# A change to a kernel

A Trainium2 kernel in raw Bass. Each change is traced through the code before it is run; then its result is given, and at the end why.

## The inputs

From the reference program:

~~~python
D_MODEL = 1024
BATCH = 1
SEQ = 256
DEPTH = 2
N_HEADS = 8
HEAD_DIM = 64
V_HEAD_DIM = 2 * HEAD_DIM
ATTN_QK_W = N_HEADS * 2 * HEAD_DIM
ATTN_V_W = N_HEADS * V_HEAD_DIM
Q_BLOCK = 128
CONV_W = 1024
CONV_K = 3
NUM_BUCKETS = 32
MAX_DISTANCE = 128
FF_DENSE = 2816
N_EXPERTS = 8
TOP_K = 2
FF_EXPERT = 3584
RMS_EPS = 1e-6
IN_W = 2 * ATTN_QK_W + ATTN_V_W + 3 * CONV_W + 2 * D_MODEL
N_DENSE_LAYERS = (DEPTH + 1) // 2
N_MOE_LAYERS = DEPTH // 2
kernel_name = "hybrid_diffattn_shortconv_moe_trunk"
_drawn_inputs = setup_inputs
def setup_inputs(seed: int = 0) -> dict:
    key = jax.random.key(seed)
    ks = jax.random.split(key, 17)
    f32 = jnp.float32
    nrm = lambda k, shape, s: (jax.random.normal(k, shape, f32) * s)
    x = jax.random.normal(ks[0], (BATCH, SEQ, D_MODEL), f32)
    rel_bias = nrm(ks[1], (NUM_BUCKETS, N_HEADS), 0.5)
    mix_norm_g = 1.0 + nrm(ks[2], (DEPTH, D_MODEL), 0.02)
    w_in = nrm(ks[3], (DEPTH, D_MODEL, IN_W), D_MODEL ** -0.5)
    lam_qk = nrm(ks[4], (DEPTH, 4, HEAD_DIM), 0.1)
    subln_g = 1.0 + nrm(ks[5], (DEPTH, V_HEAD_DIM), 0.02)
    conv_w = nrm(ks[6], (DEPTH, CONV_K, CONV_W), CONV_K ** -0.5)
    w_o_attn = nrm(ks[7], (DEPTH, ATTN_V_W, D_MODEL), ATTN_V_W ** -0.5)
    w_o_conv = nrm(ks[8], (DEPTH, CONV_W, D_MODEL), CONV_W ** -0.5)
    w_o = nrm(ks[9], (DEPTH, D_MODEL, D_MODEL), D_MODEL ** -0.5)
    ffn_norm_g = 1.0 + nrm(ks[10], (DEPTH, D_MODEL), 0.02)
    dense_w_gate_up = nrm(ks[11], (N_DENSE_LAYERS, D_MODEL, 2 * FF_DENSE), D_MODEL ** -0.5)
    dense_w_down = nrm(ks[12], (N_DENSE_LAYERS, FF_DENSE, D_MODEL), FF_DENSE ** -0.5)
    router_w = nrm(ks[13], (N_MOE_LAYERS, D_MODEL, N_EXPERTS), D_MODEL ** -0.5)
    expert_w_gate_up = nrm(ks[14], (N_MOE_LAYERS, N_EXPERTS, D_MODEL, 2 * FF_EXPERT), D_MODEL ** -0.5)
    expert_w_down = nrm(ks[15], (N_MOE_LAYERS, N_EXPERTS, FF_EXPERT, D_MODEL), FF_EXPERT ** -0.5)
    final_norm_g = 1.0 + nrm(ks[16], (D_MODEL,), 0.02)
    return {"x": x, "rel_bias": rel_bias, "mix_norm_g": mix_norm_g, "w_in": w_in,
            "lam_qk": lam_qk, "subln_g": subln_g, "conv_w": conv_w,
            "w_o_attn": w_o_attn, "w_o_conv": w_o_conv, "w_o": w_o,
            "ffn_norm_g": ffn_norm_g, "dense_w_gate_up": dense_w_gate_up,
            "dense_w_down": dense_w_down, "router_w": router_w,
            "expert_w_gate_up": expert_w_gate_up, "expert_w_down": expert_w_down,
            "final_norm_g": final_norm_g}
def setup_inputs(seed=0):
    import zlib
    import numpy as np
    out = dict(_drawn_inputs(seed))
    spreads = {}
    factors = {}
    for name, (base, spread) in spreads.items():
        noise = np.random.default_rng([zlib.crc32(name.encode()), seed]).standard_normal(out[name].shape)
        drawn = base * np.exp(spread * noise) if base else spread * noise
        out[name] = __import__('jax').numpy.asarray(drawn.astype(out[name].dtype))
    for name, factor in factors.items():
        out[name] = (out[name] * factor).astype(out[name].dtype)
    return out
~~~

## The kernel

This version passes the check below. Parts that the changes do not touch are left out, as marked.

~~~python
import math
from contextlib import ExitStack
import concourse.bass as bass
from concourse import mybir
P = 128
F32 = mybir.dt.float32
F32R = mybir.dt.float32r
I32 = mybir.dt.int32
ALU = mybir.AluOpType
ACT = mybir.ActivationFunctionType
AX = mybir.AxisListType.X
D = 1024
SEQ = 256
TT = SEQ // P
# ... lines 15 to 22 left out
EXPERTS = 8
CHUNK = 512
# ... lines 25 to 30 left out
SLOTS = 4
COLS = EXPERTS + 2 * SLOTS
# ... lines 33 to 41 left out
LEAD = 3
BODY_STEP = LEAD + 2 * (MSTEPS - LEAD)
# ... lines 44 to 77 left out
    uses, last, at, before_it = {b: 0 for b in (4, 5, 6, 7)}, {}, {}, {}
# ... lines 79 to 92 left out
def build(nc, x, rel_bias, mix_norm_g, lam_qk, subln_g, conv_w, ffn_norm_g, router_w, final_norm_g,
          mix_slabs, dense_slabs, expert_slabs, bucket_of, out):
    lines = nc.dram_tensor("bias_lines", (HEADS, P, LINE), F32, kind="Internal").ap()
    with ExitStack() as ctx:
        def sb(name, shape, dt=F32):
            return ctx.enter_context(nc.sbuf_tensor(name, shape, dt))
        def sem(name):
            return ctx.enter_context(nc.semaphore(name))
# ... lines 101 to 103 left out
        X = sb("X", [P, TT, D])
# ... lines 105 to 115 left out
        with ExitStack() as trunk:
            def shared(name, shape, dt=F32):
                return trunk.enter_context(nc.sbuf_tensor(name, shape, dt))
# ... lines 119 to 130 left out
        before = sb("before", [P, P])
# ... lines 132 to 159 left out
        first = sb("first", [P, TT, EXPERTS])
# ... lines 161 to 165 left out
        narrow = sb("narrow", [P, EXPERTS])
# ... lines 167 to 172 left out
        gates = sb("gates", [P, TT, EXPERTS])
        src = sb("src", [P, 5, 2 * EXPERTS])
        seats = sb("seats", [P, 2 * TT, COLS + 2])
        next_seats = sb("next_seats", [P, TT])
        ctl = sb("ctl", [P, 1 + COLS])
        ctl_i = sb("ctl_i", [P, 1 + COLS], I32)
# ... lines 179 to 219 left out
        col_no = squares[:, :, :].rearrange("p t e -> p (t e)")[:, 0:COLS * 2 * EXPERTS].rearrange(
            "p (c e) -> p c e", c=COLS)
        wins, draws = beats[:, 0, :, :], ties[:, 0, :, :]
        terms = rows[:, CHUNK:CHUNK + 2 * COLS * 2 * EXPERTS].rearrange("p (r c e) -> p r c e", r=2, c=COLS)
# ... lines 224 to 252 left out
        cT_hi_ready, cT_lo_ready = sem("cT_hi_ready"), sem("cT_lo_ready")
        sig_ready, mT_hi_ready, mT_lo_ready = sem("sig_ready"), sem("mT_hi_ready"), sem("mT_lo_ready")
        d_silu, d_rows, d_turn, d_hi, d_lo = sem("d_silu"), sem("d_rows"), sem("d_turn"), sem("d_hi"), sem("d_lo")
        rtr_hi_ready, rtr_lo_ready = sem("rtr_hi_ready"), sem("rtr_lo_ready")
        logits_ps, gap_ready, gap_exp, mask_ready, place_ps = (
            sem("logits_ps"), sem("gap_ready"), sem("gap_exp"), sem("mask_ready"), sem("place_ps"))
# ... lines 259 to 264 stand in the diff
        def lo_turned(q, t, g):
            return 4 * q + 2 * t + g + 1
        def normed(q):
            return route_rows if q == 3 else hrow
        spread_ps, spread_ready = sem("spread_ps"), sem("spread_ready")
        gather_ps, xg_act, xg_dve = sem("gather_ps"), sem("xg_act"), sem("xg_dve")
# ... lines 271 to 273 left out
        col_ready, iota_ready = sem("col_ready"), sem("iota_ready")
# ... lines 275 to 289 left out
        def load_half(sp, n, src, cyc=0, slot_free=False):
            if n >= RAW and not slot_free:
                sp.wait_ge(lo_ready, n - RAW + 1 + RAW * cyc)
            sp.dma_start(w_raw[:, n % RAW, :], src).then_inc(landed[n % RAW], 16)
        def load_early(sp, n, src):
            sp.wait_ge(lo_ready, n - RAW + 1)
            sp.sem_inc(landed[n % RAW], 16)
            sp.dma_start(early_raw[n], src).then_inc(early_in[n], 16)
        def hi_slot_free(act, n, cyc, opening):
            if n < MOE0 or opening and n < MOE0 + 2:
                if n >= SPLIT:
                    act.wait_ge(half_used, n - SPLIT + 1 + RAW * cyc)
            elif opening and n == MOE0 + 2:
                job_in_bank(act, DEPTH - 1, ("turn_m", 1), 7)
            elif opening and n == MOE0 + 3:
                act.wait_ge(logits_ps, TT)
            elif opening and n == MOE0 + 4:
# ... lines 307 to 311 left out
        def split_hi(act, n, cyc=0):
            opening = is_opening(n, cyc)
            early = opening and n in early_raw
# ... lines 315 to 317 left out
            hi_slot_free(act, n, cyc, opening)
# ... lines 319 to 323 left out
        def split_lo(eng, n, cyc=0):
# ... lines 325 to 331 left out
        def product(pe, dst, hi, lo, whi, wlo, first, last):
            pe.matmul(dst, hi, whi, start=first, stop=False, skip_group_check=True)
# ... lines 334 to 384 left out
        def _(sp):
# ... lines 386 to 417 left out
                load_half(sp, MIX0[1] + s, mixer_source(1, s))
            def gate_up(e, m):
                return [one(expert_slabs, BLOCK_HALVES * e + 6 * m + i) for i in range(4)]
            def down_rows(e, m):
                return [one(expert_slabs, BLOCK_HALVES * e + 6 * m + 4 + i) for i in range(2)]
# ... lines 423 to 436 stand in the diff
            def expert_of(g):
                return sp.value_load(ctl_i[0:1, bass.ds(g + 1, 1)], min_val=0, max_val=EXPERTS - 1)
# ... lines 439 to 445 stand in the diff
                return gate[:2] + down_rows(before_it, m) + gate[2:]
            def body(j):
                ends = expert_of(2 * j + 1)
                for i in range(MSTEPS):
                    n = BODY_HALF + 12 * i
                    m = (i + MSTEPS - LEAD) % MSTEPS
                    if i == LEAD:
                        begins = expert_of(2 * j + 3)
                    load_all(n, gate_up(ends if i < LEAD else begins, m) +
                             down_rows(ends if i <= LEAD else begins, (m - 1) % MSTEPS), BODY_STEPS * j)
                    if i == 0:
                        e_w, ended = expert_of(2 * j + 2), expert_of(2 * j)
                    load_all(n + 6, wide_halves(e_w, i, e_w if i else ended, (i - 1) % MSTEPS), BODY_STEPS * j)
# ... lines 459 to 463 left out
            n, m = BODY_HALF, MSTEPS - LEAD
            load_all(n, gate_up(ends, m) + down_rows(ends, m - 1) + down_rows(ended, MSTEPS - 1) +
                     gate_up(ends, m + 1) + down_rows(ends, m) + gate_up(ends, m + 2) +
                     down_rows(ends, m + 1) + down_rows(ends, m + 2), BODY_STEPS * duos)
# ... lines 468 to 471 left out
        def _(pool):
# ... lines 473 to 486 left out
            def chain(ins):
                count[0] += 1
                ins.then_inc(pool_step, 1)
                pool.wait_ge(pool_step, count[0])
            for h in range(2):
                chain(pool.iota(src[:, 0, EXPERTS * h:EXPERTS * (h + 1)], pattern=[[1, EXPERTS]], base=0,
                                channel_multiplier=0, allow_small_or_imprecise_dtypes=True))
            v, t_, y = head_nw[0][:, :], head_nw[1][:, :], head_nwi[:, :].bitcast(F32)
            def head_norm(head):
                pool.wait_ge(o_ss, 2 * head + 2)
                chain(pool.tensor_scalar(v, head_ss[:, :], 1.0 / P, EPS, ALU.mult, ALU.add))
                chain(pool.tensor_scalar(head_nwi[:, :], v.bitcast(I32), -0.5, float(0x5F3759DF), ALU.mult, ALU.add))
                chain(pool.tensor_scalar(v, v, -0.5, None, ALU.mult))
                for _ in range(3):
                    chain(pool.tensor_tensor(t_, y, y, ALU.mult))
                    chain(pool.tensor_tensor(t_, t_, v, ALU.mult))
                    chain(pool.tensor_scalar(t_, t_, 1.5, None, ALU.add))
# ... lines 504 to 519 left out
            for c in range(COLS):
                pool.memset(col_no[:, c, :], float(c)).then_inc(const_ready, 1)
            pool.wait_ge(places_out, 1)
            chain(pool.tensor_copy(key[:, :], places[:, 2, :]))
            chain(pool.tensor_scalar(key[:, 0:1], key[:, 0:1], 4.0 * SEQ, None, ALU.add))
            square = [P, EXPERTS, EXPERTS]
            theirs, own = key[:, :].unsqueeze(1).to_broadcast(square), key[:, :].unsqueeze(2).to_broadcast(square)
# ... lines 527 to 529 left out
            chain(pool.tensor_scalar(wins[:, :, :], wins[:, :, :], 0.0, None, ALU.is_gt))
            chain(pool.tensor_tensor(wins[:, :, :], wins[:, :, :], draws[:, :, :], ALU.add))
            for n in (4, 2):
                chain(pool.tensor_tensor(wins[:, :, 0:n], wins[:, :, 0:n], wins[:, :, n:2 * n], ALU.add))
            chain(pool.tensor_tensor(order_of[:, :], wins[:, :, 0], wins[:, :, 1], ALU.add))
            chain(pool.tensor_scalar(narrow[:, :], order_of[:, :], WIDE - 0.5, None, ALU.is_gt))
# ... lines 536 to 541 stand in the diff
                act.wait_ge(conv_ps, 1)
                act.activation(convT[:, :, :, :].rearrange("p l w c -> p (l w c)"),
                               bank[4][:, LINE:LINE + DEPTH * 3 * KC], ACT.Copy).then_inc(conv_sb, 1)
                act.wait_ge(line_ps, 1)
                act.activation(bias[:, 0, :], bank[5][:, 0:LINE], ACT.Copy).then_inc(line_sb, 1)
                act.wait_ge(line_sb, 1)
                act.dma_start(lines.rearrange("h (r c) j -> (h r) c j", r=COPIES),
                              bias[:, 0, :].unsqueeze(1).to_broadcast([P, P // COPIES, LINE])).then_inc(line_out, 16)
# ... lines 550 to 729 left out
            def experts():
# ... lines 731 to 749 left out
                def take_y(b, at, first):
                    act.wait_ge(half_used, at)
                    act.wait_ge(scatter_ps, 4 * b)
                    for hf in range(2):
                        act.activation(y_hi[:, CHUNK * hf:CHUNK * (hf + 1)], bank[first + hf][:, :],
# ... lines 755 to 762 left out
                def gate_rest(at, bk=0):
                    act.wait_ge(half_used, at)
                    act.activation(gate_low, bank[bk][:, :], ACT.Copy).then_inc(low_ready, 1)
                def up_rest(at, bk=1):
                    act.wait_ge(half_used, at)
                    act.activation(up_low, bank[bk][:, :], ACT.Copy).then_inc(low_ready, 1)
# ... lines 769 to 778 left out
                                   ACT.Copy).then_inc(spread_ready, 1)
                def hi(c, *halves):
                    for i in halves:
                        split_hi(act, MOE0 + i, c)
                def pair_of_steps(i, j, n, cyc):
# ... lines 784 to 801 stand in the diff
                        take_y(2 * j + 2, at + 6, 6)
                    hi(cyc, n + 12)
                    if i == 2:
                        gathered_n(j + 1)
                    silu(s + 1, at + 8)
# ... lines 807 to 815 left out
                def opening_steps():
                    used = MOE0
                    silu(0, used + 2)
                    hi(0, 6, 7, 8, 9)
                    silu(1, used + 6)
                    turn_hi(0, 0)
                    hi(0, 10, 11, 12, 13)
                    spread_out(0, spread_w, 7)
# ... lines 824 to 832 stand in the diff
                    n, cyc = BODY_HALF, BODY_STEPS * j
                    s, v = BODY_STEP + BODY_STEPS * j, MSTEPS * j + MSTEPS - LEAD
                    at = MOE0 + n + RAW * cyc
                    hi(cyc, n + 6)
                    gate_rest(at + 2)
                    hi(cyc, n + 7)
                    turn_hi(s - 1, 0)
                    hi(cyc, n + 8)
                    up_rest(at + 4)
                    summed_silu(s, v)
                    hi(cyc, n + 9, n + 10, n + 11)
# ... lines 844 to 860 stand in the diff
                for i in range(2):
                    gathered(0, i, 6 + i)
                for i in (4, 5):
                    split_hi(act, MOE0 + i)
                opening_steps()
# ... lines 866 to 901 left out
        def _(dve):
            count = [0]
            def chain(ins):
                count[0] += 1
                ins.then_inc(dve_step, 1)
                dve.wait_ge(dve_step, count[0])
            def rsqrt_of(sums, scale):
                v, t, y = nw[0][:, :], nw[1][:, :], nwi[:, :].bitcast(F32)
                chain(dve.tensor_scalar(v, sums, scale, EPS, ALU.mult, ALU.add))
                chain(dve.tensor_scalar(nwi[:, :], v.bitcast(I32), -0.5, float(0x5F3759DF), ALU.mult, ALU.add))
                for i in range(3):
# ... lines 913 to 915 left out
                    chain(dve.scalar_tensor_tensor(out=last, in0=t, scalar=1.5, in1=y, op0=ALU.add, op1=ALU.mult))
# ... lines 917 to 933 left out
            def add_sums(q, t, hf):
# ... lines 935 to 940 left out
                dve.tensor_tensor(X[:, t, cols], X[:, t, cols], bank[b][:, :], ALU.add).then_inc(x_new, 1)
# ... lines 942 to 987 left out
            def mixer(layer):
                n0 = MIX0[layer]
                for s in range(MIX_HALVES + 1):
# ... lines 991 to 997 left out
                    for kind, i in jobs:
                        if kind == "scores":
                            for m in range(2):
# ... lines 1001 to 1003 left out
                                chain(dve.tensor_tensor(prob[:, m, :], bank[4 + m][:, 0:LINE], bias[:, i, :],
                                                        ALU.add))
                            chain(dve.tensor_reduce(nmax[:, 0:2], prob[:, :, 0:P], AX, ALU.max, negate=True))
                            dve.tensor_reduce(nmax[:, 2:4], prob[:, :, P:LINE], AX, ALU.max,
# ... lines 1008 to 1012 left out
                    for u in range(UNITS):
# ... lines 1014 to 1026 left out
                        if kind in ("q", "k"):
                            buf = kT if kind == "k" else qT
                            scales = rs_row.unsqueeze(1).to_broadcast([P, 2, SEQ])
# ... lines 1030 to 1051 left out
                        if kind == "attn":
# ... lines 1053 to 1057 left out
                            for t in range(TT):
                                dve.tensor_tensor(merged[:, t, cols], sig_attn[i][:, t], sig_conv[:, t, cols],
                                                  ALU.add).then_inc(merged_ready, 1)
# ... lines 1061 to 1069 left out
                    for kind, i in jobs:
                        head = HEADS * layer + i
                        if kind == "scores":
# ... lines 1073 to 1084 left out
                            for t, c0, c1 in ((0, 0, P), (1, P, LINE)):
                                dve.scalar_tensor_tensor(out=wgt[:, c0:c1], in0=prob[:, 1, c0:c1],
                                                         scalar=recip[:, 2 * t + 1:2 * t + 2], in1=wgt[:, c0:c1],
                                                         op0=ALU.mult, op1=ALU.add).then_inc(wgt_ready, 1)
# ... lines 1089 to 1093 left out
                        if kind == "turn_u":
# ... lines 1095 to 1097 left out
                            for tap in (1, 0):
                                for c in range(4):
                                    w = convT[:, layer, tap, 4 * i + c:4 * i + c + 1]
                                    src = uT[:, c, tap:tap + SEQ]
                                    ins = dve.scalar_tensor_tensor(out=yTv[:, c, :], in0=src, scalar=w,
                                                                   in1=yTv[:, c, :], op0=ALU.mult, op1=ALU.add)
# ... lines 1104 to 1108 left out
                            dve.tensor_tensor(yTv, yTv, rs_row.unsqueeze(1).to_broadcast([P, 4, SEQ]),
# ... lines 1110 to 1116 left out
            def dense():
                def gated(m):
                    for t in range(TT):
                        dve.wait_ge(d_silu, 2 * m + t + 1)
                        if t == 0:
                            dve.wait_ge(d_lo, m + 1)
                        dve.scalar_tensor_tensor(out=tok_c(rows)[:, t, 0:FFW], in0=bank[t][:, FFW:2 * FFW],
                                                 scalar=rs[:, t:t + 1], in1=tok_c(part)[:, t, 0:FFW],
                                                 op0=ALU.mult, op1=ALU.mult).then_inc(d_rows, 1)
# ... lines 1126 to 1131 left out
                gated(0)
                split_lo(dve, n0 + 3)
                def step(it, i, last=False):
# ... lines 1135 to 1141 left out
                    gated(m)
# ... lines 1143 to 1150 left out
            def route():
                square = [P, TT, EXPERTS, EXPERTS]
                dve.wait_ge(const_ready, 5)
                for t in range(TT):
# ... lines 1155 to 1157 left out
                    chain(dve.scalar_tensor_tensor(out=logits[:, t, :], in0=bank[t][:, 0:EXPERTS], scalar=rs[:, t:t + 1],
                                                   in1=logits[:, t, :], op0=ALU.mult, op1=ALU.add))
                row, col = logits[:, :, :].unsqueeze(2).to_broadcast(square), logits[:, :, :].unsqueeze(3).to_broadcast(square)
# ... lines 1161 to 1163 left out
                chain(dve.tensor_tensor(ties[:, :, :, :], ties[:, :, :, :],
                                        earlier[:, :, :].unsqueeze(1).to_broadcast(square), ALU.mult))
                chain(dve.tensor_tensor(beats[:, :, :, :], beats[:, :, :, :], ties[:, :, :, :], ALU.add))
                chain(dve.tensor_reduce(rank[:, :, :], beats[:, :, :, :], AX, ALU.add))
# ... lines 1168 to 1176 left out
                chain(dve.tensor_reduce(top[:, :, :], picked[:, :, :, :], AX, ALU.add))
# ... lines 1178 to 1181 left out
                dve.scalar_tensor_tensor(out=first[:, :, 0:1], in0=place[:, :, 0:1], scalar=float(P), in1=mask[:, :, 0:1],
                                         op0=ALU.is_lt, op1=ALU.mult).then_inc(first_ready, 1)
                dve.wait_ge(first_ready, 1)
                dve.scalar_tensor_tensor(out=seats[:, 0:TT, 0:1], in0=place[:, :, 0:1], scalar=1.0, in1=first[:, :, 0:1],
                                         op0=ALU.add, op1=ALU.mult).then_inc(seats_ready, 1)
                dve.wait_ge(seats_ready, 1)
                for t in range(TT):
                    dve.tensor_scalar(pick[:, t, :], iota_1[:, :], seats[:, t, 0:1], None,
                                      ALU.is_equal).then_inc(pick_ready, 1)
                split_lo(dve, MOE0 + 1)
            def route_gates():
                both = [P, 2, TT, EXPERTS]
                dve.wait_ge(gap_exp, 1)
                chain(dve.tensor_scalar(top[:, 1, :], gap[:, :], 1.0, None, ALU.add))
                chain(dve.reciprocal(top[:, 0, :], top[:, 1, :]))
                chain(dve.tensor_tensor(top[:, 1, :], gap[:, :], top[:, 0, :], ALU.mult))
                chain(dve.tensor_tensor(picked[:, :, :, :], chosen[:, :, :, :],
                                        top[:, :, :].unsqueeze(3).to_broadcast(both), ALU.mult))
                dve.tensor_tensor(gates[:, :, :], picked[:, 0, :, :], picked[:, 1, :, :],
                                  ALU.add).then_inc(gates_ready, 1)
                dve.wait_ge(gates_ready, 1)
                chain(dve.tensor_copy(seats[:, TT:2 * TT, 0:1], gates[:, :, 0:1]))
            def file_experts():
                dve.wait_ge(ranked, 1)
                square = [P, EXPERTS, EXPERTS]
                chain(dve.tensor_tensor(wins[:, :, :], earlier[:, :, :], over[:, :].unsqueeze(1).to_broadcast(square),
                                        ALU.mult))
                chain(dve.tensor_reduce(count_a[:, :], wins[:, :, :], AX, ALU.add))
                chain(dve.tensor_tensor(count_a[:, :], count_a[:, :], over[:, :], ALU.add))
                n_over = count_a[:, EXPERTS - 1:EXPERTS]
                chain(dve.tensor_scalar(ctl[:, 0:1], n_over, float(DUOS), None, ALU.add))
                chain(dve.tensor_scalar(count_b[:, :], count_a[:, :], 2.0, float(EXPERTS - 1), ALU.mult, ALU.add))
                chain(dve.tensor_tensor(count_b[:, :], count_b[:, :], over[:, :], ALU.mult))
                chain(dve.tensor_scalar(col_of[:, EXPERTS:2 * EXPERTS], count_b[:, :], 1.0, None, ALU.subtract))
                chain(dve.tensor_scalar(count_b[:, :], order_of[:, :], EXPERTS - 1.5, 2.0, ALU.is_gt, ALU.mult))
                chain(dve.tensor_scalar(order_of[:, :], order_of[:, :], 2.0, None, ALU.mult))
                chain(dve.scalar_tensor_tensor(out=count_b[:, :], in0=count_b[:, :], scalar=n_over, in1=order_of[:, :],
                                               op0=ALU.mult, op1=ALU.add))
                chain(dve.scalar_tensor_tensor(out=col_of[:, 0:EXPERTS], in0=narrow[:, :], scalar=float(1 - EXPERTS),
                                               in1=count_b[:, :], op0=ALU.mult, op1=ALU.add))
            def name_experts():
                dve.wait_ge(const_ready, 5 + COLS)
                chain(dve.tensor_tensor(col_no[:, :, :], col_no[:, :, :],
                                        col_of[:, :].unsqueeze(1).to_broadcast([P, COLS, 2 * EXPERTS]), ALU.subtract))
                chain(dve.tensor_scalar(col_no[:, :, :], col_no[:, :, :], 0.0, None, ALU.is_equal))
                chain(dve.tensor_tensor(terms[:, 0, :, :], src[:, 0, :].unsqueeze(1).to_broadcast([P, COLS, 2 * EXPERTS]),
                                        col_no[:, :, :], ALU.mult))
                chain(dve.tensor_reduce(ctl[:, 1:1 + COLS], terms[:, 0, :, :], AX, ALU.add))
                dve.tensor_copy(ctl_i[:, :], ctl[:, :]).then_inc(route_ready, 1)
            def seat_rows():
                each = [P, TT, EXPERTS]
                main, rest = src[:, 1:3, 0:EXPERTS], src[:, 1:3, EXPERTS:2 * EXPERTS]
                chain(dve.tensor_tensor(rest, places[:, 0:2, :], cap[:, :].unsqueeze(1).to_broadcast(each), ALU.subtract))
                chain(dve.scalar_tensor_tensor(out=within[:, :, :], in0=rest, scalar=0.0, in1=mask[:, :, :],
                                               op0=ALU.is_lt, op1=ALU.mult))
                chain(dve.scalar_tensor_tensor(out=main, in0=places[:, 0:2, :], scalar=1.0, in1=within[:, :, :],
                                               op0=ALU.add, op1=ALU.mult))
# ... lines 1239 to 1252 stand in the diff
                dve.scalar_tensor_tensor(out=iota_n[:, :], in0=upper[:, :], scalar=float(-NARROW), in1=iota_1[:, :],
                                         op0=ALU.mult, op1=ALU.add).then_inc(iota_ready, 1)
                dve.wait_ge(iota_ready, 1)
            def experts():
                for sm, n in ((e_rows, 1), (e_lo, 1), (y_hi_ready, 2), (scatter_ps, 4), (x_add, 4)):
                    dve.sem_inc(sm, n)
                dve.sem_inc(moe_init, 1)
# ... lines 1260 to 1265 stand in the diff
                    to, numbers = (pick_n, iota_n) if narrow_one else (pick, iota_1)
                    for t in range(TT):
                        dve.tensor_scalar(to[:, t, :], numbers[:, :], next_seats[:, t:t + 1], None,
                                          ALU.is_equal).then_inc(pick_ready, 1)
                def gathered(w, i, bk):
                    dve.wait_ge(xg_act, 2 * w + i + 1)
# ... lines 1272 to 1274 left out
                    dve.wait_ge(n_act, g + 1)
                    dve.tensor_tensor(xg_n[:, :, NARROW:P], bank[3][:, :].rearrange("p (k s) -> p k s", s=NARROW),
                                      xg_n[:, :, 0:NARROW], ALU.subtract).then_inc(n_dve, 1)
                def take_y(b, first):
                    for hf in range(2):
                        dve.wait_ge(y_hi_ready, 2 * b + hf + 1)
# ... lines 1281 to 1286 stand in the diff
                def add_to_rows(b, i, mine, banks, order=((0, 0), (0, 1), (1, 0), (1, 1))):
                    t, hf = order[i]
                    dve.wait_ge(scatter_ps, 4 * b + i + 1)
                    cols = slice(CHUNK * hf, CHUNK * (hf + 1))
                    dve.scalar_tensor_tensor(out=X[:, t, cols], in0=bank[banks[i]][:, :],
                                             scalar=gates_now[:, t, mine:mine + 1], in1=X[:, t, cols],
                                             op0=ALU.mult, op1=ALU.add).then_inc(x_add, 1)
# ... lines 1294 to 1301 left out
                def gated(s, at):
                    dve.wait_ge(half_used, at)
                    product_rows(s)
# ... lines 1305 to 1314 left out
                def lo(c, *halves):
                    for i in halves:
                        split_lo(dve, MOE0 + i, c)
                def pair_of_steps(i, j, n, cyc):
                    s, v = BODY_STEP + BODY_STEPS * j + 2 * i, MSTEPS * j + MSTEPS - LEAD + i
                    at = MOE0 + n + RAW * cyc
                    opening = isinstance(j, int) and j < 0
                    ended, after = i == LEAD and not opening, i == LEAD + 1 and not opening
# ... lines 1323 to 1330 left out
                    if i == 1:
                        keep_gates(j)
# ... lines 1333 to 1358 left out
                    gated(s + 1, at + 12)
# ... lines 1360 to 1363 left out
                        add_narrow(j, 0)
                    if i == 6:
                        gathered(j + 2, 0, 3)
                    lo(cyc, n + 17)
                    if ended:
# ... lines 1369 to 1399 stand in the diff
                    n, cyc = BODY_HALF, BODY_STEPS * j
                    s, v = BODY_STEP + BODY_STEPS * j, MSTEPS * j + MSTEPS - LEAD
                    banks = (3, 0, 1, 3)
                    lo(cyc, n + 6, n + 7)
                    turn_lo(s - 1, 0)
                    lo(cyc, n + 8, n + 9, n + 10)
# ... lines 1406 to 1426 stand in the diff
                route_gates()
                gathered(0, 1, 7)
                for i in (3, 4, 5):
                    split_lo(dve, MOE0 + i)
                opening_steps()
# ... lines 1432 to 1444 left out
            def constants():
                dve.wait_ge(lam_in, 16)
                for i in range(2):
                    chain(dve.tensor_tensor(lamq[:, :, 2 * i, :], lamq[:, :, 2 * i, :], lamq[:, :, 2 * i + 1, :], ALU.mult))
                    chain(dve.tensor_reduce(lam4[:, i, :], lamq[:, :, 2 * i, :], AX, ALU.add))
# ... lines 1450 to 1463 left out
            dve.tensor_copy(relb_bc, relb[:, :].unsqueeze(2).to_broadcast([64, HEADS, COPIES])).then_inc(relb_ready, 1)
# ... lines 1465 to 1476 left out
            chain(dve.tensor_tensor(ssq[:, :], half_ss[:, 0, :], half_ss[:, 1, :], ALU.add))
# ... lines 1478 to 1482 left out
        def _(pe):
# ... lines 1484 to 1640 left out
            def dense():
# ... lines 1642 to 1650 left out
                def gate_up(n, cyc):
                    for hf in range(2):
                        pe.wait_ge(lo_ready, n + hf + 1 + RAW * cyc)
                        for t in range(TT):
                            ins = tile_half(n, hf, t)
                        ins.then_inc(half_used, 1)
# ... lines 1657 to 1675 left out
                def down(n, cyc, m, turned=None):
                    pe.wait_ge(lo_ready, n + 1 + RAW * cyc)
                    down_tile(n, m, 0, ffT_hi, ffT_lo)
                    if turned:
                        turn(turned)
                    down_tile(n, m, 1, ffT_hi, ffT_lo).then_inc(half_used, 1)
# ... lines 1682 to 1685 left out
                with pe.Fori(0, (FSTEPS - 3) // 2) as it:
                    for i in range(2):
                        m = 2 * it + 1 + i
                        gate_up(n0 + 2 + 3 * i, it)
                        down(n0 + 4 + 3 * i, it, m - 1)
                        turn(m)
                it = (FSTEPS - 3) // 2
                gate_up(n0 + 2, it)
                down(n0 + 4, it, FSTEPS - 3)
                turn(FSTEPS - 2)
                gate_up(n0 + 5, it)
                down(n0 + 7, it, FSTEPS - 2, turned=FSTEPS - 1)
# ... lines 1698 to 1702 left out
            def experts():
# ... lines 1704 to 1725 left out
                for dst, terms in ((slice(0, 8), ((before, 0),)), (slice(8, 16), ((ones, 0), (before, 1))),
                                   (slice(16, 24), ((ones, 0), (ones, 1)))):
                    for i, (left, t) in enumerate(terms):
                        ins = pe.matmul(bank[5][:, dst], left[:, :], mask[:, t, :], start=i == 0, stop=i == len(terms) - 1)
                ins.then_inc(place_ps, 1)
                zeros(4)
                def gather_n(g):
                    pe.wait_ge(pick_ready, 4 * g + 4)
# ... lines 1734 to 1739 left out
                def gather(w, i, bk):
                    pe.wait_ge(pick_ready, 4 * w + 2)
# ... lines 1742 to 1747 left out
                def both_parts(dst, x, whi, wlo, first, last):
                    pe.matmul(dst, x, whi, start=first, stop=False, skip_group_check=True)
# ... lines 1750 to 1773 left out
                def spread(g, by, bk):
                    pe.wait_ge(pick_ready, 2 * g + 2)
# ... lines 1776 to 1782 left out
                def unit_half(n, cyc, b, hf, narrow=False, low=None):
                    pe.wait_ge(lo_ready, MOE0 + n + hf + 1 + RAW * cyc)
                    for c in range(4):
# ... lines 1786 to 1790 left out
                        if narrow:
# ... lines 1792 to 1795 left out
                def unit(n, cyc, b, narrow=False, low=None):
                    for hf in range(2):
                        unit_half(n, cyc, b, hf, narrow, low if hf == 0 else None)
                def down_half(n, cyc, s, par, i, narrow=False, first=False):
                    pe.wait_ge(e_lo, s + 2)
                    pe.wait_ge(lo_ready, MOE0 + n + i + 1 + RAW * cyc)
                    for j in range(2):
                        whi, wlo = half_parts(MOE0 + n + i, 2, j)
                        at = slice(P * (2 * i + j), P * (2 * i + j) + P)
                        for hf in range(2):
                            cols = slice(CHUNK * hf, CHUNK * (hf + 1))
                            start = first and i + j == 0
                            if narrow:
# ... lines 1809 to 1814 left out
                def down(n, cyc, s, par, narrow=False, first=False):
                    for i in range(2):
                        down_half(n, cyc, s, par, i, narrow, first)
                def rows_in(w, i):
                    pe.wait_ge(xg_act, 2 * w + i + 1)
                    pe.wait_ge(xg_dve, 2 * w + i + 1)
                def pair_of_steps(i, j, n, cyc):
# ... lines 1822 to 1827 stand in the diff
                    unit(n, cyc, 0, narrow=True)
# ... lines 1829 to 1834 stand in the diff
                    if i == 1:
                        scatter_wide(j, 0, 1, 2)
                    if i == 2:
                        pe.wait_ge(x_add, 8 * j + 8)
                        spread(2 * j + 2, pick, 3)
                    if i == 5:
                        if not opening:
                            pe.wait_ge(x_add, 8 * j + 12)
# ... lines 1843 to 1849 stand in the diff
                    unit_half(n + 6, cyc, 0, 0, low=v)
                    if i == 0:
                        rows_in(j + 1, 1)
                    unit_half(n + 6, cyc, 0, 1)
                    if i == 1:
# ... lines 1855 to 1858 left out
                    down(n + 8, cyc, s - 1, 0, first=i == 1)
# ... lines 1860 to 1866 left out
                    if i == LEAD and not opening:
                        scatter_narrow(j, 0, 1, 2)
                def opening_steps():
# ... lines 1870 to 1874 left out
                    unit(4, 0, 0)
                    turn(0)
                    pe.wait_ge(places_out, 1)
                    unit(6, 0, 1)
                    spread(0, pick, 7)
                    pe.wait_ge(e_silu, 2)
# ... lines 1881 to 1888 stand in the diff
                        pair_of_steps(i, -1, BODY_HALF - BODY_HALVES + 12 * i, 0)
                def closing_steps(j):
                    n, cyc = BODY_HALF, BODY_STEPS * j
                    s, v = BODY_STEP + BODY_STEPS * j, MSTEPS * j + MSTEPS - LEAD
                    pe.wait_ge(e_silu, s)
                    unit(n, cyc, 0, narrow=True)
                    turn(s - 1)
                    unit(n + 2, cyc, 1, narrow=True)
                    add_low(v, 0)
                    down(n + 4, cyc, s - 2, 1, narrow=True)
# ... lines 1899 to 1902 left out
                    unit(n + 8, cyc, 0, narrow=True)
                    turn(s)
                    unit(n + 10, cyc, 1, narrow=True)
                    add_low(v + 1, 0)
                    down(n + 12, cyc, s, 1, narrow=True)
# ... lines 1908 to 1910 left out
                    unit(n + 14, cyc, 4, narrow=True)
                    unit(n + 16, cyc, 5, narrow=True)
# ... lines 1913 to 1915 left out
                    down_half(n + 18, cyc, s + 1, 0, 0, narrow=True)
                    add_low(v + 2, 1, 4)
                    down_half(n + 18, cyc, s + 1, 0, 1, narrow=True)
                    scatter_wide(j, 3, banks=banks)
                    turn(s + 2)
                    down(n + 20, cyc, s + 2, 1, narrow=True)
# ... lines 1922 to 1997 left out
def kernel(**inputs):
# ... lines 1999 to 2003 left out
    def feed(name, a):
        arrays[name] = np.ascontiguousarray(a)
        args.append(nc.dram_tensor(name, arrays[name].shape, F32, kind="ExternalInput").ap())
# ... lines 2007 to 2017 left out
~~~

## The check

Each version is built for the chip and then run in the instruction-level simulator with its race detector on. The run must end, and the outputs must be finite and agree with the reference within bounds. A version can fail by a data race, a semaphore race, a deadlock, NaN or inf, wrong values, a read of memory that it has not written, or a refusal by the build. The simulator fills memory that was never written with NaN and refuses most reads of bytes that still belong to an earlier tile.

## Change 1, to the kernel above

~~~diff
--- before.py
+++ after.py
@@ -259,6 +259,7 @@
         rank_ready, places_out, first_ready, seats_ready, gates_ready = (
             sem("rank_ready"), sem("places_out"), sem("first_ready"), sem("seats_ready"), sem("gates_ready"))
         ranked, route_ready, moe_init = sem("ranked"), sem("route_ready"), sem("moe_init")
+        rows_seated, gates_seated = sem("rows_seated"), sem("gates_seated")
         e_silu, e_rows, e_turn, e_hi, e_lo = sem("e_silu"), sem("e_rows"), sem("e_turn"), sem("e_hi"), sem("e_lo")
         y_hi_ready, y_lo_ready, scatter_ps, x_add = sem("y_hi_ready"), sem("y_lo_ready"), sem("scatter_ps"), sem("x_add")
         pick_ready = sem("pick_ready")
@@ -423,14 +424,14 @@
             def load_all(n, halves, cyc):
                 for i, half in enumerate(halves):
                     load_half(sp, MOE0 + n + i, half, cyc)
-            first = gate_up(0, 0) + gate_up(0, 1) + gate_up(0, 2) + down_rows(0, 0)
+            first = gate_up(0, 0) + gate_up(0, 1) + gate_up(0, 2) + down_rows(0, 0) + down_rows(0, 1)
             for n in range(3):
                 load_half(sp, MOE0 + n, first[n])
             job_in_bank(sp, 1, ("values", HEADS - 1), 7)
             load_early(sp, MOE0 + 3, first[3])
             sp.wait_ge(biased, DEPTH * HEADS)
             load_early(sp, MOE0 + 4, first[4])
-            for n in range(5, 14):
+            for n in range(5, 16):
                 load_half(sp, MOE0 + n, first[n], slot_free=n in (9, 10))
             sp.wait_ge(route_ready, 1)
             duos = sp.value_load(ctl_i[0:1, 0:1], min_val=DUOS, max_val=DUOS + SLOTS)
@@ -439,7 +440,10 @@
             e_n = sp.value_load(ctl_i[0:1, 2:3], min_val=0, max_val=EXPERTS - 1)
             for q in range(MSTEPS - LEAD):
                 n = 6 * LEAD - 4 + 12 * q
-                load_all(n, gate_up(e_n, q) + (down_rows(e_n, q - 1) if q else down_rows(0, LEAD - 2)), 0)
+                if q:
+                    load_all(n, gate_up(e_n, q) + down_rows(e_n, q - 1), 0)
+                else:
+                    load_all(n + 2, gate_up(e_n, 0), 0)
                 load_all(n + 6, gate_up(0, LEAD + q)[:2] + down_rows(0, LEAD + q - 1) + gate_up(0, LEAD + q)[2:], 0)
             def wide_halves(e, i, before_it, m):
                 gate = gate_up(e, i)
@@ -536,6 +540,17 @@
             chain(pool.tensor_scalar(cap[:, :], narrow[:, :], float(NARROW - P), float(P), ALU.mult, ALU.add))
             chain(pool.tensor_tensor(over[:, :], places[:, 2, :], cap[:, :], ALU.subtract))
             pool.tensor_scalar(over[:, :], over[:, :], 0.0, None, ALU.is_gt).then_inc(ranked, 1)
+            pool.wait_ge(gates_ready, 1)
+            for h in range(2):
+                chain(pool.tensor_copy(src[:, 3:5, EXPERTS * h:EXPERTS * (h + 1)], gates[:, :, :]))
+            pool.wait_ge(rows_seated, 1)
+            for t in range(TT):
+                chain(pool.tensor_tensor(terms[:, t, :, :], src[:, 3 + t, :].unsqueeze(1).to_broadcast([P, COLS, 2 * EXPERTS]),
+                                         col_no[:, :, :], ALU.mult))
+            for n in (8, 4, 2):
+                chain(pool.tensor_tensor(terms[:, :, :, 0:n], terms[:, :, :, 0:n], terms[:, :, :, n:2 * n], ALU.add))
+            pool.tensor_tensor(seats[:, TT:2 * TT, 1:COLS], terms[:, :, 1:COLS, 0], terms[:, :, 1:COLS, 1],
+                               ALU.add).then_inc(gates_seated, 1)
         @block.scalar
         def _(act):
             def bias_lines():
@@ -784,18 +799,22 @@
                     s, v = BODY_STEP + BODY_STEPS * j + 2 * i, MSTEPS * j + MSTEPS - LEAD + i
                     at = MOE0 + n + RAW * cyc
                     opening = isinstance(j, int) and j < 0
+                    begins = opening and i == LEAD
                     hi(cyc, n + 6)
-                    gate_rest(at + 2)
+                    if not begins:
+                        gate_rest(at + 2)
                     hi(cyc, n + 7)
                     if i == 0:
                         gathered(j + 1, 1, 3)
+                    if begins:
+                        gate_rest(at + 4)
                     turn_hi(s - 1, 0)
                     hi(cyc, n + 8)
                     if i == 2:
                         spread_out(2 * j + 2, spread_w, 3)
                     if i == 5:
                         spread_out(2 * j + 3, spread_n, 3)
-                    up_rest(at + 4)
+                    up_rest(at + (6 if begins else 4))
                     summed_silu(s, v)
                     hi(cyc, n + 9, n + 10, n + 11)
                     if i == LEAD and not opening:
@@ -824,9 +843,9 @@
                     hi(0, 14)
                     silu(2, used + 10)
                     turn_hi(1, 1)
-                    hi(0, 15, 16, 17)
+                    hi(0, 15, 16)
                     gathered_n(0)
-                    hi(0, 18, 19)
+                    hi(0, 17, 18, 19)
                     for i in range(LEAD, MSTEPS):
                         pair_of_steps(i, -1, BODY_HALF - BODY_HALVES + 12 * i, 0)
                 def closing_steps(j):
@@ -844,17 +863,19 @@
                     take_y(2 * j + 1, at + 8, 4)
                     hi(cyc, n + 12)
                     gate_rest(at + 10)
+                    hi(cyc, n + 13)
                     two_hi(s, 1)
-                    hi(cyc, n + 13)
+                    hi(cyc, n + 14)
                     up_rest(at + 12)
+                    hi(cyc, n + 15)
                     summed_silu(s + 1, v + 1)
-                    hi(cyc, n + 14, n + 15, n + 16)
+                    hi(cyc, n + 16, n + 17)
                     gate_rest(at + 16, 4)
-                    hi(cyc, n + 17, n + 18)
+                    hi(cyc, n + 18, n + 19)
                     two_hi(s + 1, 0)
                     up_rest(at + 18, 5)
                     summed_silu(s + 2, v + 2, 4)
-                    hi(cyc, n + 19, n + 20, n + 21)
+                    hi(cyc, n + 20, n + 21)
                     two_hi(s + 2, 1)
                     take_y(2 * j + 2, at + 22, 6)
                 act.wait_ge(moe_init, 1)
@@ -1239,14 +1260,13 @@
                 chain(dve.tensor_tensor(within[:, :, :], mask[:, :, :], within[:, :, :], ALU.subtract))
                 chain(dve.scalar_tensor_tensor(out=rest, in0=rest, scalar=1.0, in1=within[:, :, :],
                                                op0=ALU.add, op1=ALU.mult))
-                chain(dve.tensor_copy(src[:, 3:5, 0:EXPERTS], gates[:, :, :]))
-                chain(dve.tensor_copy(src[:, 3:5, EXPERTS:2 * EXPERTS], gates[:, :, :]))
                 chain(dve.memset(seats[:, :, COLS:COLS + 2], 0.0))
-            def seat_columns(r):
+            def seat_columns():
                 shape = [P, 2, COLS, 2 * EXPERTS]
-                chain(dve.tensor_tensor(terms[:, :, :, :], src[:, r + 1:r + 3, :].unsqueeze(2).to_broadcast(shape),
+                chain(dve.tensor_tensor(terms[:, :, :, :], src[:, 1:3, :].unsqueeze(2).to_broadcast(shape),
                                         col_no[:, :, :].unsqueeze(1).to_broadcast(shape), ALU.mult))
-                chain(dve.tensor_reduce(seats[:, r:r + 2, 1:COLS], terms[:, :, 1:COLS, :], AX, ALU.add))
+                dve.tensor_reduce(seats[:, 0:TT, 1:COLS], terms[:, :, 1:COLS, :], AX, ALU.add).then_inc(rows_seated, 1)
+                dve.wait_ge(rows_seated, 1)
             def duo_constants():
                 dve.tensor_copy(shift_r[:, 0:NARROW], ident[:, NARROW:P]).then_inc(shift_ready, 1)
                 dve.tensor_copy(shift_r[:, NARROW:P], zero_r[:, 0:NARROW]).then_inc(shift_ready, 1)
@@ -1260,6 +1280,7 @@
                 route()
                 def pick_set(g, n, narrow_one):
                     dve.wait_ge(spread_ps, n)
+                    dve.wait_ge(pick_ready, 2 * g)
                     dve.tensor_copy(next_seats[:, :], seats[:, 0:TT, bass.ds(g, 1)].rearrange(
                         "p t o -> p (t o)")).then_inc(col_ready, 1)
                     dve.wait_ge(col_ready, g)
@@ -1281,6 +1302,7 @@
                         dve.tensor_tensor(y_lo[:, CHUNK * hf:CHUNK * (hf + 1)], bank[first + hf][:, :],
                                           y_hi[:, CHUNK * hf:CHUNK * (hf + 1)], ALU.subtract).then_inc(y_lo_ready, 1)
                 def keep_gates(j):
+                    dve.wait_ge(gates_seated, 1)
                     dve.wait_ge(x_add, 8 * j + 4)
                     dve.tensor_copy(gates_now[:, :, :], seats[:, TT:2 * TT, bass.ds(2 * j, 2)]).then_inc(gates_kept, 1)
                     dve.wait_ge(gates_kept, j + 1)
@@ -1369,31 +1391,30 @@
                         add_narrow(j, 1)
                 def opening_steps():
                     used = MOE0
+                    lo(0, 6)
                     gated(0, used + 4)
-                    lo(0, 6)
+                    file_experts()
                     lo(0, 7)
-                    file_experts()
+                    name_experts()
                     lo(0, 8)
                     turn_lo(0, 0)
-                    name_experts()
-                    lo(0, 9, 10)
+                    lo(0, 9)
                     gated(1, used + 8)
+                    lo(0, 10)
+                    seat_rows()
                     lo(0, 11)
-                    seat_rows()
-                    seat_columns(0)
+                    seat_columns()
                     lo(0, 12)
                     turn_lo(1, 1)
+                    lo(0, 13)
+                    gated(2, used + 12)
                     duo_constants()
                     pick_set(1, 1, True)
-                    lo(0, 13)
-                    seat_columns(2)
-                    lo(0, 14)
-                    gated(2, used + 12)
-                    lo(0, 15)
+                    lo(0, 14, 15)
                     pick_set(2, 1, False)
-                    lo(0, 16, 17)
+                    lo(0, 16)
                     gathered_n(0)
-                    lo(0, 18, 19)
+                    lo(0, 17, 18, 19)
                     for i in range(LEAD, MSTEPS):
                         pair_of_steps(i, -1, BODY_HALF - BODY_HALVES + 12 * i, 0)
                 def closing_steps(j):
@@ -1406,21 +1427,20 @@
                     summed(s, v)
                     lo(cyc, n + 11)
                     take_y(2 * j + 1, 4)
-                    lo(cyc, n + 12)
+                    lo(cyc, n + 12, n + 13)
                     two_lo(s, 1)
-                    lo(cyc, n + 13, n + 14, n + 15)
+                    lo(cyc, n + 14, n + 15)
+                    keep_gates(j)
                     summed(s + 1, v + 1)
-                    lo(cyc, n + 16, n + 17, n + 18)
+                    lo(cyc, n + 16, n + 17, n + 18, n + 19)
                     two_lo(s + 1, 0)
-                    keep_gates(j)
-                    lo(cyc, n + 19)
                     add_wide(j, 0, banks)
                     add_wide(j, 1, banks)
+                    lo(cyc, n + 20)
                     summed(s + 2, v + 2, 5)
                     add_wide(j, 2, banks)
-                    lo(cyc, n + 20)
+                    lo(cyc, n + 21)
                     two_lo(s + 2, 1)
-                    lo(cyc, n + 21)
                     add_wide(j, 3, banks)
                 split_lo(dve, MOE0 + 2)
                 gathered(0, 0, 6)
@@ -1822,6 +1842,9 @@
                     s, v = BODY_STEP + BODY_STEPS * j + 2 * i, MSTEPS * j + MSTEPS - LEAD + i
                     opening = isinstance(j, int) and j < 0
                     pe.wait_ge(e_silu, s)
+                    if opening and i == LEAD:
+                        down(n, cyc, s - 2, 1)
+                        n += 2
                     if i == LEAD:
                         pe.wait_ge(n_act, j + 2)
                         pe.wait_ge(n_dve, j + 2)
@@ -1829,6 +1852,8 @@
                     turn(s - 1)
                     unit(n + 2, cyc, 1, narrow=True)
                     add_low(v, 0)
+                    if opening and i == LEAD:
+                        n -= 2
                     if i == 0:
                         pe.wait_ge(xg_dve, 2 * j + 3)
                         gather(j + 1, 1, 3)
@@ -1843,7 +1868,8 @@
                         spread(2 * j + 3, pick_n, 3)
                     if i == LEAD + 1 and not opening:
                         pe.wait_ge(x_add, 8 * j + 10)
-                    down(n + 4, cyc, s - 2, 1, narrow=not (opening and i == LEAD), first=i == LEAD + 1)
+                    if i != LEAD or not opening:
+                        down(n + 4, cyc, s - 2, 1, narrow=True, first=i == LEAD + 1)
                     if i == LEAD + 1 and not opening:
                         scatter_narrow(j, 3)
                     pe.wait_ge(e_silu, s + 1)
@@ -1881,8 +1907,8 @@
                     unit(8, 0, 0)
                     turn(1)
                     unit(10, 0, 1)
+                    down(12, 0, 0, 0, first=True)
                     gather_n(0)
-                    down(12, 0, 0, 0, first=True)
                     pe.wait_ge(shift_ready, 2)
                     pe.wait_ge(spread_ready, 1)
                     for i in range(LEAD, MSTEPS):
~~~

### Trace

1. Hunks in order.
- H1: new semaphores `rows_seated`, `gates_seated`.
- H2 (SP): `first` gains `down_rows(0, 1)`; the loop runs halves 5..15.
- H3 (SP): q=0 loads only `gate_up(e_n, 0)` at n+2.
- H4 (Pool): copies `gates` into `src[:, 3:5]`, multiplies into `terms`, tree-adds, writes `seats[:, TT:2*TT, 1:COLS]`.
- H5 (ACT pair_of_steps): for `begins`, `gate_rest(at+4)` moves after `hi(n+7)`, and `up_rest(at+6)`.
- H6, H7 (ACT opening, closing): `hi` calls regrouped.
- H8 (DVE): gate copies removed; `seat_columns` handles rows 1:3 only and increments `rows_seated`.
- H9: `pick_set` waits `pick_ready >= 2g`.
- H10: `keep_gates` waits `gates_seated`.
- H11, H12 (DVE opening, closing): reordered.
- H13–H15 (PE pair_of_steps): the opening `down` moves to the front at half n, and the units shift by 2.
- H16 (PE): `down(12)` before `gather_n(0)`.

2. Half numbering. With LEAD=3 and q=0, n=14. Before: 14–17 gate_up(e_n,0), 18–19 down_rows(0,1). After: `first` has 12+2+2=16 entries, 14–15 are down_rows(0,1), and `load_all(16, gate_up(e_n,0))` fills 16–19. On PE the opening pair i=3 starts at n=14, the first half after `down(12)`. New order: `down(14, s-2, 1)`, `unit(16)`, `unit(18)`, then n returns to 14 and `unit_half(n+6)` is 20. The old call had narrow false for this case; the new call takes the default false, and `first` was false (i≠LEAD+1). The contents agree, and PE consumes halves in ascending order, so `half_used` still counts in order.

3. ACT waits. at=MOE0+14. The narrow gate (16,17) is finished at half_used=MOE0+18=at+4. The narrow up (18,19) is finished at at+6. Both match H5.

4. Removed waits for the moved `down`. It formerly followed `n_act`, `n_dve` and `turn(s-1)`. It reads the parity-1 turned rows of s-2=1, and `down_half` carries `pe.wait_ge(e_lo, s + 2)`, which is 3. With the preset of 1, that needs `turn_lo(0,0)` and `turn_lo(1,1)`, both early on DVE. The `lo_ready` waits for 14 and 15 are in the same function. Nothing it reads comes from the gather.

5. Slot reuse. `hi_slot_free` shows `half_used >= n - SPLIT + 1`. In the passing pairs `hi(n+6)` precedes `gate_rest(at+2)` and `hi(n+7)` follows it. In the passing opening `silu(0, used+2)` follows `split_hi` of 4 and 5. Both fit SPLIT=6: hi(k) needs PE to have finished half k−6. SPLIT and the later branches are left out, so this is a working value.

6. Deadlock in the opening?
- ACT: `hi(15,16)` need halves 9 and 10. `gathered_n(0)` needs PE `gather_n(0)`, now after `down(12)`, which needs lo 12, lo 13 and `e_lo >= 2`. DVE issues these before `pick_set(1)`.
- `gather_n(0)` waits `pick_ready >= 4`: 2 from `route` plus 2 from `pick_set(1)`. On DVE that follows `gated(2, used+12)`, which needs `unit(10)` and `silu(2)`; `silu(2)` precedes `gathered_n` on ACT.
- DVE `lo(16)` needs hi 16, issued before ACT's `gathered_n`. hi 17–19 need halves 11–13, all done.
- In the begins pair, hi 20 and 21 need halves 14 and 15, now the first thing PE does. `gate_rest(at+4)` needs lo 16 and 17 and `n_dve`, which DVE issues before its pair. hi 22 needs half 16, and `up_rest(at+6)` needs lo 18 and 19.
- SP loads 16 onward after `route_ready`, from `name_experts`, which follows `lo(7)`. SP's loads up to 15 wait only on lo of n−RAW+1 or lower. DVE needs only half 7 before `name_experts`, so no cycle forms.

7. Deadlock in the closing. PE order: units n, n+2, down n+4, (n+6,7 left out), units n+8, n+10, `add_low(v+1)`, down n+12, units n+14, n+16, down halves n+18, n+19.
- hi(n+13) needs half n+7, before `turn(s)`, so `two_hi(s,1)` is reachable.
- hi(n+14) needs n+8; hi(n+15) needs n+9; both precede `add_low(v+1)`, so `summed_silu(s+1)` follows.
- hi(n+16,17) need n+10, n+11. hi(n+18,19) need n+12, n+13, whose `down` needs `two_lo(s,1)`, earlier on DVE.
- DVE `lo(n+20)` sits before `summed(s+2)`. ACT issues hi(n+20) after `summed_silu(s+2)`, which needs PE `add_low(v+2)`, not DVE `summed(s+2)`. The `add_low(v+2, 0, 4)` that it needs follows `unit(n+16)`, needing lo n+16 and n+17, both before `lo(n+20)`. The passing code had `add_wide(0,1)` already ahead of `summed(s+2)`; the matching scatters are in left-out lines.
- `lo(n+21)` needs hi(n+21), issued before `two_hi(s+2)`. The chain resolves.
- `keep_gates(j)` moves earlier and waits `x_add >= 8j+4`, adds from the preceding body. It overwrites `gates_now` only after those adds.

8. Pool operands. `gates`, `src`, `terms` (a view of `rows`), `col_no` and `seats` are SBUF. Shapes: `src[:,3:5,8 cols]` matches `gates` [P,2,8]; COLS=16, so `terms` is [P,2,16,16] and the tree 8,4,2 leaves columns 0 and 1. `tensor_copy` and `tensor_tensor` mult and add are ordinary Pool operations. Each core keeps its own partitions, and `chain` waits after each step.

9. Pool ordering. `gates_ready` follows the write of `gates`. `src[:,3:5]` is disjoint from DVE's rows 0–2. `rows_seated` fires after DVE's reduce has read `terms`. `col_no` was finalised in chained `name_experts` steps before it. The seats write covers rows 2:4, columns 1:16; DVE's column-0 copy and `memset` of columns 16:18 are other bytes. The reader `keep_gates` waits `gates_seated >= 1`, a single increment.

10. Aliasing. `terms` is `rows[:, 512:1024]`, and `col_no` lies in `squares`. Before the change DVE alone used them here. Now Pool holds them until `gates_seated`, which DVE first awaits in `keep_gates`, at i==1 of the first body pair. Does anything write those bytes in between? `gated(2)` runs `product_rows`, whose target is left out. The passing code wrote `terms` between `gated(1)` and `gated(2)` while PE turned the rows, and the offset CHUNK points to expert rows in columns 0:512. Whether the summed or add_low buffers (`gate_low`, `up_low`) or a `squares` alias overlap is in lines left out. The printed lines show no overlapping access.

11. `pick_set`. Previously other chained steps separated sets 1 and 2. `pick_ready >= 2g` is 2 for g=1, where nothing has read `next_seats` yet, and 4 for g=2, the count after the previous set has read `next_seats`. That closes the write-after-read on `next_seats`. `pick_set(1)` reads `seats[:,0:TT]` after `dve.wait_ge(rows_seated, 1)`, and `iota_n` after `iota_ready`. `pick_set(2)` overwrites `pick` after `spread_ps >= 1`, and `spread(0)` follows the first gathers on PE.

12. Weighing. Half contents, wait counts and dependency chains agree on the printed lines. The riskiest new access is Pool's write of `terms` and `seats`, closed in front by `pool.wait_ge(rows_seated, 1)` and behind by `dve.wait_ge(gates_seated, 1)`. The residual risk is an unseen alias of `rows` or `squares` in that window, which would be a data race. The forecast is a pass.

Verdict before the run: it passes the check (chance of passing: 66 in 100).

### Result

The version passed the check. It also gave the right result on a Trainium2 chip.

## Why change 1 passed

A near version failed with a data race:

~~~text
RaceCondition: Single-core race (core 0)
WRITE(next_seats) without proper synchronization with prior op READ(next_seats) which is DVE instruction #620, but this WRITE is only synchronized with DVE instructions through #619.
Prior Instruction I-7880 : DVE TensorScalarPtr wait:S[col_ready]>=1 out=[dt.float32@prob_set+384:[[768, 128], [1, 128]]] in=[dt.float32@prob_set+256:[[768, 128], [1, 128]], dt.float32@next_seats_set:[[2, 128], [1, 1]]] op0=AluOpType.is_equal reverse0=False op1=AluOpType.bypass reverse1=False apply_transpose=False is_tensor_scalar_addr=False is_scalar_tensor_tensor=False is_tensor_tensor_scan=False negate_second_output=False  update:S[pick_ready]++1
[cut]
~~~

From that version to this one:

~~~diff
--- before.py
+++ after.py
@@ -1281,4 +1281,5 @@
                 def pick_set(g, n, narrow_one):
                     dve.wait_ge(spread_ps, n)
+                    dve.wait_ge(pick_ready, 2 * g)
                     dve.tensor_copy(next_seats[:, :], seats[:, 0:TT, bass.ds(g, 1)].rearrange(
                         "p t o -> p (t o)")).then_inc(col_ready, 1)
~~~

The tightest place is `next_seats` in `pick_set`. Each call writes it with `dve.tensor_copy` and reads it as the pointer scalar of two `tensor_scalar` ops, each adding 1 to `pick_ready`. Before the change the chained `seat_columns(2)` stood between `pick_set(1, 1, True)` and `pick_set(2, 1, False)`; its `dve_step` wait protected the second write. The change moves that work to Pool and leaves only `lo(0, 14, 15)` between them.

`dve.wait_ge(pick_ready, 2 * g)` replaces that protection: `route` gives 2, set 1 gives 2 more, so the wait for 4 at g=2 passes only after both reads.

The near version lacks that line. Its message names the read, #620, a TensorScalarPtr waiting on `col_ready>=1` and incrementing `pick_ready`: the first read of set 1. The write is likely the copy of set 2, synchronized only through #619, likely the copy of set 1.

The rule read from the message: a VectorE write after a VectorE read of the same bytes needs a semaphore wait or an explicit drain that covers the read; queue order does not count. The Trainium skill, "VectorE: DVE Perf Modes", states stale data for read-after-write between Vector ops without a semaphore and does not say so for write-after-read. The near version on a chip: not run.

The new Pool work is fenced by `rows_seated` and `gates_seated`.

The trace in hindsight. Step 11 closed the real risk with the right line and counts (2, then 4); step 12 nevertheless ranked the Pool write as the riskiest access instead of `next_seats`.

Step 6 is false in "wait only on lo": half 3 also follows `job_in_bank(sp, 1, ("values", HEADS - 1), 7)` and half 4 `sp.wait_ge(biased, DEPTH * HEADS)`. Both stand unchanged and closed no cycle.

Steps 5 to 7 rested on the guessed SPLIT=6; steps 2 to 4 inferred PE's n=14 and s=3 from left-out constants; step 10 rested on left-out aliases. The run settles these doubts for the tested inputs: no deadlock, and no race on `rows` or `squares`.

To carry over. When a self-waiting (chained) step is moved off an engine or reordered in raw Bass, check each scratch buffer that the engine reads before that spot and rewrites after it, since the removed wait may have been the one covering the read. Count the semaphore that the readers increment up to the new wait.
